# RMSNorm and SiLU kernel: six rotating block tiles become one ring tile, blocks 1 and 2 share one load, and the first SiLU is issued earlier

A Trainium2 kernel in Tile, reviewed for correctness before it was run.

## The reference

~~~python
import numpy as np
def setup_inputs():
    batch, seq_len, hidden = 8, 1024, 2048
    return {
        "x": np.random.randn(batch, seq_len, hidden).astype(np.float32),
        "gamma": np.random.randn(hidden).astype(np.float32),
        "eps": np.float32(1e-5),
    }
def reference(x: np.ndarray, gamma: np.ndarray, eps: np.float32) -> np.ndarray:
    rms = np.sqrt(np.mean(x ** 2, axis=-1, keepdims=True) + eps)
    out = gamma * x / rms
    return (out * (1 / (1 + np.exp(-out)))).astype(np.float32)
import numpy as _np_drawn
_drawn = setup_inputs
def setup_inputs():
    _np_drawn.random.seed(199216027)
    return _drawn()
~~~

## The kernel before

This version passed the check below.

~~~python
from contextlib import ExitStack
import concourse.bass as bass
import concourse.tile as tile
from concourse import bass_utils, mybir
from concourse._compat import with_exitstack
ACT = mybir.ActivationFunctionType
ALU = mybir.AluOpType
@with_exitstack
def tile_rmsnorm_silu_kernel(
    ctx: ExitStack,
    tc: tile.TileContext,
    x: bass.AP,
    gamma: bass.AP,
    eps: bass.AP,
    out: bass.AP,
):
    nc = tc.nc
    P = nc.NUM_PARTITIONS
    f32 = mybir.dt.float32
    x2 = x.flatten_outer_dims()
    o2 = out.flatten_outer_dims()
    n, d = x2.shape
    J = 4
    BUFS = 6
    nblk = n // (P * J)
    xb = x2.rearrange("(b p j) d -> b p (j d)", p=P, j=J)
    ob = o2.rearrange("(b p j) d -> b p (j d)", p=P, j=J)
    singles = ctx.enter_context(tc.tile_pool(name="singles", bufs=1))
    pool = ctx.enter_context(tc.tile_pool(name="pool", bufs=BUFS))
    small = ctx.enter_context(tc.tile_pool(name="small", bufs=2))
    psum = ctx.enter_context(tc.tile_pool(name="psum", bufs=1, space=bass.MemoryType.PSUM))
    Q = 4
    w = d // Q
    g = singles.tile([P, d], f32)
    eps_t = singles.tile([P, 1], f32)
    ones = singles.tile([P, P], f32)
    junk_a = psum.tile([P, d], f32, name="junk_a")
    junk_v = psum.tile([P, d], f32, name="junk_v")
    blocks, sss, rmss, rstds = {}, {}, {}, {}
    def load(b):
        xt = pool.tile([P, J * d], f32, name="xt")
        nc.scalar.dma_start(out=xt, in_=xb[b])
        blocks[b] = xt
    def row(b, j):
        return blocks[b][:, j * d:(j + 1) * d]
    def squares_scalar(b, loads=()):
        sss[b] = small.tile([P, J], f32, name="ss")
        for j in range(share(b)):
            nc.scalar.activation(out=junk_a, in_=row(b, j), func=ACT.Square,
                                 accum_out=sss[b][:, j:j + 1])
            if j == 0:
                for s in loads:
                    load(s)
    def squares_vector(b):
        for j in range(share(b), J):
            nc.vector.tensor_tensor_reduce(
                out=junk_v, in0=row(b, j), in1=row(b, j), scale=1.0, scalar=0.0,
                op0=ALU.mult, op1=ALU.add, accum_out=sss[b][:, j:j + 1])
    def share(b):
        return 1 if 4 <= b <= 12 and b % 2 == 0 else 2
    def root(b):
        rms = small.tile([P, J], f32, name="rms")
        nc.scalar.activation(out=rms, in_=sss.pop(b), func=ACT.Sqrt, scale=1.0 / d, bias=eps_t)
        rmss[b] = rms
    def invert(b):
        rstd = small.tile([P, J], f32, name="rstd")
        nc.vector.reciprocal(out=rstd, in_=rmss.pop(b))
        rstds[b] = rstd
    def multiply(b):
        for j in range(J):
            nc.vector.scalar_tensor_tensor(out=row(b, j), in0=row(b, j), scalar=rstds[b][:, j:j + 1],
                                           in1=g, op0=ALU.mult, op1=ALU.mult)
    def silu(b):
        for h in range(0, J, 2):
            cols = slice(h * d, (h + 2) * d)
            nc.scalar.activation(out=blocks[b][:, cols], in_=blocks[b][:, cols], func=ACT.Silu)
        store(b)
    def store(b):
        nc.sync.dma_start(out=ob[b], in_=blocks[b])
    with tc.manual_schedule():
        load(0)
        nc.vector.memset(ones, 1.0)
        nc.vector.memset(eps_t, float(eps))
        nc.scalar.activation(out=junk_a[:, 0:1], in_=ones[:, 0:1], func=ACT.Square)
        nc.sync.dma_start(out=g[0:1, :], in_=bass.AP(tensor=gamma.tensor, offset=gamma.offset, ap=[[d, 1], [1, d]]))
        for c in range(Q):
            cols = slice(c * w, (c + 1) * w)
            nc.tensor.matmul(junk_v[:, cols], ones[0:1, :], g[0:1, cols], start=True, stop=True)
        load(1)
        nc.vector.tensor_copy(out=g, in_=junk_v)
        nc.scalar.copy(out=junk_a[:, 0:1], in_=junk_v[:, d - 1:d])
        for b in range(2, BUFS):
            load(b)
        last = nblk - 1
        SOON = 3
        squares_scalar(0)
        squares_vector(0)
        root(0)
        invert(0)
        for b in range(last):
            loads = [b + 3] if BUFS <= b + 3 < nblk else []
            if b < SOON:
                multiply(b)
                squares_scalar(b + 1, loads)
                silu(b)
                squares_vector(b + 1)
                root(b + 1)
            elif b < last - 1:
                squares_scalar(b + 1, loads)
                squares_vector(b + 1)
                root(b + 1)
                multiply(b)
                silu(b)
            else:
                multiply(b)
                squares_scalar(b + 1)
                silu(b)
                squares_vector(b + 1)
                root(b + 1)
            if b + 1 < last:
                invert(b + 1)
        for j in range(J):
            if j == J // 2:
                invert(last)
            nc.vector.tensor_mul(out=row(last, j), in0=row(last, j), in1=g)
        for j in range(J):
            nc.scalar.activation(out=row(last, j), in_=row(last, j), func=ACT.Silu,
                                 scale=rstds[last][:, j:j + 1])
        store(last)
_INS = ['x', 'gamma', 'eps']
_OUTS = [((8, 1024, 2048), 'float32')]
_NUMBERS = {'eps': 9.999999747378752e-06}
def kernel(**inputs):
    import numpy as _np
    import concourse.bacc as _bacc
    import concourse.tile as _tile
    from concourse import mybir as _mybir
    from concourse.bass_utils import run_bass_kernel_spmd as _run
    nc = _bacc.Bacc("TRN2", target_bir_lowering=False, num_devices=1)
    arrays, args = {}, []
    for name in _INS:
        if name in _NUMBERS:
            args.append(_NUMBERS[name])
            continue
        a = _np.ascontiguousarray(inputs[name])
        if a.dtype.kind in "iu":
            a = a.astype(_np.int64)
        arrays[f"in_{name}_dram"] = a
        args.append(nc.dram_tensor(f"in_{name}_dram", a.shape, _mybir.dt.from_np(a.dtype), kind="ExternalInput").ap())
    for i, (shape, dtype) in enumerate(_OUTS):
        dt = _mybir.dt.from_np(_np.dtype(dtype))
        args.append(nc.dram_tensor(f"out_{i}_dram", shape, dt, kind="ExternalOutput").ap())
    with _tile.TileContext(nc) as tc:
        tile_rmsnorm_silu_kernel(tc, *args)
    r = _run(nc, [arrays], core_ids=[0])
    got = tuple(r.results[0][f"out_{i}_dram"] for i in range(len(_OUTS)))
    return got[0]
~~~

## The change

The six-slot block pool is replaced by one SBUF tile, `ring`, whose column ranges serve as the six slots. Slots 1 and 2 are therefore adjacent and can be filled by a single DMA with 64 KiB per partition. Blocks 1 and 2 are remapped in DRAM so that each partition holds eight consecutive rows, and their stores use the same mapping. Block 0's SiLU now precedes block 1's squares on ScalarE, so that the first store starts sooner.

~~~diff
--- before.py
+++ after.py
@@ -22,26 +22,38 @@
     n, d = x2.shape
     J = 4
     BUFS = 6
     nblk = n // (P * J)
-    xb = x2.rearrange("(b p j) d -> b p (j d)", p=P, j=J)
-    ob = o2.rearrange("(b p j) d -> b p (j d)", p=P, j=J)
+    PAIR = 1
+    def dram(flat, b):
+        rows = P * J
+        if b - PAIR in (0, 1):
+            k = b - PAIR
+            return pair(flat)[:, k * J * d:(k + 1) * J * d]
+        return flat[b * rows:(b + 1) * rows, :].rearrange("(p j) d -> p (j d)", j=J)
+    def pair(flat):
+        return flat[PAIR * P * J:(PAIR + 2) * P * J, :].rearrange("(p j) d -> p (j d)", j=2 * J)
     singles = ctx.enter_context(tc.tile_pool(name="singles", bufs=1))
-    pool = ctx.enter_context(tc.tile_pool(name="pool", bufs=BUFS))
     small = ctx.enter_context(tc.tile_pool(name="small", bufs=2))
     psum = ctx.enter_context(tc.tile_pool(name="psum", bufs=1, space=bass.MemoryType.PSUM))
     Q = 4
     w = d // Q
+    ring = singles.tile([P, BUFS * J * d], f32, name="xt")
     g = singles.tile([P, d], f32)
     eps_t = singles.tile([P, 1], f32)
     ones = singles.tile([P, P], f32)
     junk_a = psum.tile([P, d], f32, name="junk_a")
     junk_v = psum.tile([P, d], f32, name="junk_v")
     blocks, sss, rmss, rstds = {}, {}, {}, {}
     def load(b):
-        xt = pool.tile([P, J * d], f32, name="xt")
-        nc.scalar.dma_start(out=xt, in_=xb[b])
-        blocks[b] = xt
+        at = b % BUFS * J * d
+        blocks[b] = ring[:, at:at + J * d]
+        nc.scalar.dma_start(out=blocks[b], in_=dram(x2, b))
+    def load_pair():
+        at = PAIR * J * d
+        for k in range(2):
+            blocks[PAIR + k] = ring[:, at + k * J * d:at + (k + 1) * J * d]
+        nc.scalar.dma_start(out=ring[:, at:at + 2 * J * d], in_=pair(x2))
     def row(b, j):
         return blocks[b][:, j * d:(j + 1) * d]
     def squares_scalar(b, loads=()):
         sss[b] = small.tile([P, J], f32, name="ss")
@@ -75,9 +87,9 @@
             cols = slice(h * d, (h + 2) * d)
             nc.scalar.activation(out=blocks[b][:, cols], in_=blocks[b][:, cols], func=ACT.Silu)
         store(b)
     def store(b):
-        nc.sync.dma_start(out=ob[b], in_=blocks[b])
+        nc.sync.dma_start(out=dram(o2, b), in_=blocks[b])
     with tc.manual_schedule():
         load(0)
         nc.vector.memset(ones, 1.0)
         nc.vector.memset(eps_t, float(eps))
@@ -85,12 +97,12 @@
         nc.sync.dma_start(out=g[0:1, :], in_=bass.AP(tensor=gamma.tensor, offset=gamma.offset, ap=[[d, 1], [1, d]]))
         for c in range(Q):
             cols = slice(c * w, (c + 1) * w)
             nc.tensor.matmul(junk_v[:, cols], ones[0:1, :], g[0:1, cols], start=True, stop=True)
-        load(1)
+        load_pair()
         nc.vector.tensor_copy(out=g, in_=junk_v)
         nc.scalar.copy(out=junk_a[:, 0:1], in_=junk_v[:, d - 1:d])
-        for b in range(2, BUFS):
+        for b in range(3, BUFS):
             load(b)
         last = nblk - 1
         SOON = 3
         squares_scalar(0)
@@ -100,10 +112,13 @@
         for b in range(last):
             loads = [b + 3] if BUFS <= b + 3 < nblk else []
             if b < SOON:
                 multiply(b)
+                if b == 0:
+                    silu(b)
                 squares_scalar(b + 1, loads)
-                silu(b)
+                if b > 0:
+                    silu(b)
                 squares_vector(b + 1)
                 root(b + 1)
             elif b < last - 1:
                 squares_scalar(b + 1, loads)
~~~

## The check

The check is the build for the chip, then a run in the instruction-level simulator with its race detector on. The run must end, and the outputs must be finite and agree with the reference within bounds. The ways it can end:

A. it passes
B. a data race: two accesses to the same memory (SBUF, PSUM or DRAM) that nothing orders
C. a semaphore race: a wait that different increments can meet, or an increment or clear that is not ordered with a wait and can change what the wait sees
D. deadlock or hang: instructions wait on each other for ever, whether the build finds the cycle, the simulator stops, or the run times out
E. NaN or inf turns up in an output or on the way
F. wrong values: finite, but they differ from the reference by more than the check allows
G. a read of memory that was never written or still holds another tile's data, or an access out of bounds
H. the build refuses the kernel: no space, an operand or instruction that the hardware rules do not allow, or a check of the builder such as low-precision accumulation
I. the chip stops the program with an error

## The review, before the run

**Reuse of ring slots (least trusted).** Before, a pool slot was handed over when its tile was released. Now `at = b % BUFS * J * d` picks columns of one long-lived tile. Only tracked overlaps order a new load behind the old store, so the store must come first in program order.

With n = 8192 there are 16 blocks. Loads inside the loop are `[b + 3] if BUFS <= b + 3 < nblk`, which gives blocks 6 to 15 at trips 3 to 12. `load(b+3)` writes slot (b+3) mod 6, last used by block b−3. `store(b-3)` was issued in trip b−3, three trips earlier. For example, load 6 at trip 3 follows store 0 from trip 0, and load 15 at trip 12 follows store 9.

The load therefore gets a write-after-read wait on the store's completion. That store had waited for both `Silu` writes, which had waited for the DVE multiplies. If tracking were coarser than columns, it would add only backward waits under `manual_schedule`, which cost time but form no cycle.

**The pair load.** `load_pair` writes columns 8192 to 24575, which are slots 1 and 2. It sets `blocks[1]` and `blocks[2]` to the two halves, and both blocks' squares overlap that write. The loop `range(3, BUFS)` loads 3, 4 and 5, so nothing is skipped or loaded twice. Loads 7 and 8 later overwrite one half each, after stores 1 and 2.

**DRAM layout.** `pair(flat)` covers rows 512 to 1535 with j = 8, so partition p holds rows 512+8p to 512+8p+7. Block 1 is the first four of these and block 2 the last four. `dram(o2, b)` slices the same view for b in {1, 2}, so input and output agree. Block 0 gives b − PAIR = −1 and blocks from 3 up give at least 2, so both use the plain mapping. Rows are normalised independently, so regrouping does not change values. The two stores interleave in `out`, but their elements are disjoint. Only a detector working on bounding ranges would object.

**DMA shape.** The pair moves 16384 fp32 per partition, exactly 65536 bytes. The Trainium skill's "DMA: Bandwidth & Descriptors" discusses rows longer than 64 KiB that cannot be divided into descriptors. 16384 is a power of two, so a split would be easy. With 128 partitions the descriptor count is far below the per-engine limit it gives. Some risk of a builder rule at the exact boundary remains.

**Space.** The ring is 6·4·2048·4 = 196608 bytes per partition, the same as six 32 KiB tiles. `g` adds 8192 and `ones` 512, and `eps_t` and six `small` slots are tiny. The total is about 201 KiB, against the roughly 208 KiB usable per the Trainium skill's "SBUF — State Buffer". PSUM is unchanged at two tiles of four banks.

**Access patterns.** The ring's row pitch is 49152 elements, but it appears only as the partition step. Every free-dimension step is 1. Slicing `blocks[b]` again stays within its 8192 columns.

**Moved SiLU.** ScalarE now runs `silu(0)` before `squares_scalar(1)`. It waits for `multiply(0)`, which needs `invert(0)` and `root(0)`, both issued earlier. DVE's `squares_vector(1)` comes after `multiply(0)` and needs nothing later from ScalarE. The two conditions `b == 0` and `b > 0` issue `silu` once per trip. No cycle appears.

**Small tiles.** `ss`, `rms` and `rstd` have two slots each. `rstd(b+1)` is written after `multiply(b)` is issued, and it reuses the slot of `rstd(b-1)`, whose readers came earlier. `sss[b]` is created in `squares_scalar(b)` before `squares_vector(b)` uses it, including in the changed trip. All four columns are written for a share of 1 or 2.

**Semaphores.** The kernel names none, and Tile generates all waits. One load fewer shifts which DMA semaphores are used, but every wait still points backward.

**Uninitialised reads and numerics.** Every ring slot is fully loaded before use. `g`, `eps_t` and the arithmetic are unchanged from the version that passed.

Chances: A 91%, B 3%, C 1%, D 1%, E 0.5%, F 1%, G 0.5%, H 1.5%, I 0.5%.

Forecast: A

## The result

The version passed the check. It also gave the right result on a Trainium2 chip.

## Why

The version passed. The ring reuse and the moved SiLU are covered by program order, and the pair by matching index arithmetic. The slips named below are not run.

**Ring reuse.** The loads issued in the loop come from `loads = [b + 3] if BUFS <= b + 3 < nblk else []`. With `nblk` = 16 they are blocks 6 to 15, in trips 3 to 12. `load(b + 3)` goes to slot (b + 3) mod 6, which block b − 3 used last. `store(b - 3)` is issued inside `silu(b - 3)`, three trips earlier. For slot 1, store 1 is in trip 1 and load 7 in trip 4.

Old reads and the new write are therefore traced in the right order on the same columns. Tile can place the load's wait on the store's completion.

The ring gives up one protection. With pool tiles, each block was its own tile and could be told from the one before it in the slot. Now all six slots are columns of `ring`, so a stale read is a legal read of a live tile. If a load were traced before the old block's multiply or SiLU, Tile would keep that wrong order. The old block would then be computed from new data, giving finite wrong values (not run).

**The pair in DRAM.** `pair(flat)` gives partition p rows 512+8p to 512+8p+7. `load_pair` puts the first four in slot 1 and the last four in slot 2. The stores go through `dram(o2, b)`, which takes the same view and the columns `k * J * d:(k + 1) * J * d` with k = b − 1.

Load and store are thus inverses, and each of the 1024 rows is written once. Since every statistic is per row, the regrouping changes no value. A store that kept the plain mapping would have written all rows, but permuted among themselves (not run).

**Slots and ranges.** `load_pair` sets both `blocks[1]` and `blocks[2]`, and `range(3, BUFS)` loads 3, 4 and 5. Every slot is filled before its first read. Leaving `range(2, BUFS)` would have loaded block 2 twice with the same data, which is wasteful but correct (not run).

**The earlier SiLU.** In trip 0, `multiply(b)` is traced first, then `silu(b)`, then `squares_scalar(b + 1, loads)`. ScalarE waits for DVE's multiply. That multiply needs `invert(0)` and `root(0)`, both already traced. DVE needs nothing from a later ScalarE instruction, so there is no cycle.

The guards `b == 0` and `b > 0` exclude each other. Without the second, block 0 would be passed through SiLU twice (not run).

**Space.** The ring takes 196608 bytes per partition, the same as six 32 KiB tiles, so the total stays near 201 KiB.

**What is not settled.** The result does not show whether Tile tracks the ring by exact columns or more coarsely. Coarser tracking would add only backward waits. No timing is shown, so it is unknown whether the first store starts sooner.

## On a chip

The version also gave the right result on a Trainium2 chip, so the 64 KiB-per-partition load and the ring reuse held there for the run reported. The number of chip runs is not shown. The Trainium skill's "DMA: Bandwidth & Descriptors" says that only the full semaphore count means that all data has landed, so the ring's safety on the chip rests on Tile's waits and not on queue order.

## The review in hindsight

The forecast was right. The deciding step was "`load(b+3)` writes slot (b+3) mod 6, last used by block b−3", checked against the trip in which that block's store is issued. The check that "input and output agree" for blocks 1 and 2 closed the other main route to wrong values.

The doubt about a builder rule at exactly 65536 bytes per partition did not come true. The page cited concerns rows longer than 64 KiB, so it gave little ground for that doubt.

One point was left half said. The review noted that the release of pool tiles was gone and that the store must come first in program order, but not what kind of fault a slip would then be. A load traced too early would no longer meet a slot held by another tile. Tile would keep the traced order and the values would be wrong (not run), which is why the order of tracing, which the review did work out, is the thing to check.

## What to carry to other kernels

When rotating pool tiles become column ranges of one long-lived tile, write out for each refill which block last used the slot, and check that its last access, read or write, is traced before the refill. Under Tile the waits follow the traced order, and a read traced after the refill is still a read of a live tile. Without Tile, the kernel itself has to order the refill after that access, for example with an explicit wait on it. When a load's DRAM mapping changes for some blocks, check that the store of those same blocks uses the same mapping. When an instruction moves earlier on one engine, list what it waits for and check that all of it is already issued.
